# A change to a kernel

A Trainium2 kernel in Tile for eight cores. Each change is traced through the code before it is run; then its result is given, and at the end why.

## The reference

~~~python
import math
import jax, jax.numpy as jnp
from jax import lax
import numpy as np
D_MODEL = 1024
BATCH = 1
SEQ = 512
DEPTH = 1
D_MIX = D_MODEL
D_SSM = D_MIX // 2
D_FNO = D_MIX - D_SSM
SSM_GROUP = 16
N_SSM_GROUPS = D_SSM // SSM_GROUP
SSM_STATE = 64
N_FOURIER_GROUPS = 4
FOURIER_GROUP = D_FNO // N_FOURIER_GROUPS
DT_MIN = 1e-3
DT_MAX = 1e-1
PEER_HEADS = 8
PEER_NKEYS = 128
PEER_EXPERTS = PEER_NKEYS * PEER_NKEYS
PEER_TOPK = 16
PEER_QDIM = 256
PEER_HALF = PEER_QDIM // 2
PEER_BLOCK = 128
RMS_EPS = 1e-6
kernel_name = "hybrid_s5_fnet_peer_encoder_block"
def rmsnorm(x, g):
    xf = x.astype(jnp.float32)
    y = xf * lax.rsqrt(jnp.mean(xf * xf, axis=-1, keepdims=True) + RMS_EPS)
    return (y * g.astype(jnp.float32)).astype(x.dtype)
def _ssm_combine(e_i, e_j):
    a_i, b_i = e_i
    a_j, b_j = e_j
    return a_j * a_i, a_j * b_i + b_j
def s5_scan(u, a_re, a_im, log_step, b_re, b_im, c_re, c_im, reverse):
    f32 = jnp.float32
    lam = lax.complex(a_re.astype(f32), a_im.astype(f32))
    step = jnp.exp(log_step.astype(f32))[:, None]
    lam_bar = jnp.exp(lam * step)
    b = lax.complex(b_re.astype(f32), b_im.astype(f32))
    b_bar = ((lam_bar - 1.0) / lam)[..., None] * b
    c = lax.complex(c_re.astype(f32), c_im.astype(f32))
    bu = jnp.einsum("gpc,bsgc->bsgp", b_bar, u.astype(jnp.complex64))
    a = jnp.broadcast_to(lam_bar, (1, u.shape[1]) + lam_bar.shape)
    _, states = lax.associative_scan(_ssm_combine, (a, bu), axis=1, reverse=reverse)
    return jnp.einsum("gcp,bsgp->bsgc", c, states).real
def token_mixer(h, w_in, ssm_a_re, ssm_a_im, ssm_log_step, ssm_b_re, ssm_b_im,
                ssm_c_re, ssm_c_im, ssm_d, w_glu, w_fourier, w_out):
    bsz, seq, _ = h.shape
    f32 = jnp.float32
    z = h @ w_in
    u = z[..., :D_SSM].astype(f32).reshape(bsz, seq, N_SSM_GROUPS, SSM_GROUP)
    y = (s5_scan(u, ssm_a_re[0], ssm_a_im[0], ssm_log_step[0], ssm_b_re[0], ssm_b_im[0],
                 ssm_c_re[0], ssm_c_im[0], reverse=False)
         + s5_scan(u, ssm_a_re[1], ssm_a_im[1], ssm_log_step[1], ssm_b_re[1], ssm_b_im[1],
                   ssm_c_re[1], ssm_c_im[1], reverse=True)
         + ssm_d.astype(f32) * u)
    y = jax.nn.gelu(y.reshape(bsz, seq, D_SSM), approximate=False)
    y_ssm = (y * jax.nn.sigmoid(y @ w_glu.astype(f32))).astype(h.dtype)
    f = z[..., D_SSM:].astype(f32).reshape(bsz, seq, N_FOURIER_GROUPS, FOURIER_GROUP)
    f = jnp.fft.fft2(f, axes=(1, 3), norm="ortho").real.astype(h.dtype)
    y_fno = jnp.einsum("bsgc,gcd->bsgd", f, w_fourier).reshape(bsz, seq, D_FNO)
    return jnp.concatenate([y_ssm, y_fno], axis=-1) @ w_out
def peer_ffn(h, w_query, sub_keys, expert_u, expert_v):
    bsz, seq, d = h.shape
    tokens = h.reshape(-1, PEER_BLOCK, d)
    def block(xb):
        t = xb.shape[0]
        q = (xb @ w_query).reshape(t, PEER_HEADS, 2, PEER_HALF)
        scores = jnp.einsum("thpd,hpkd->thpk", q, sub_keys).astype(jnp.float32)
        s_val, s_idx = lax.top_k(scores, PEER_TOPK)
        cand = s_val[:, :, 0, :, None] + s_val[:, :, 1, None, :]
        cand_idx = s_idx[:, :, 0, :, None] * PEER_NKEYS + s_idx[:, :, 1, None, :]
        n_cand = PEER_TOPK * PEER_TOPK
        top_val, top_pos = lax.top_k(cand.reshape(t, PEER_HEADS, n_cand), PEER_TOPK)
        expert_idx = jnp.take_along_axis(cand_idx.reshape(t, PEER_HEADS, n_cand), top_pos, axis=-1)
        gate = jax.nn.softmax(top_val, axis=-1)
        u_sel = expert_u[expert_idx]
        v_sel = expert_v[expert_idx]
        pre = jnp.einsum("thkd,td->thk", u_sel, xb).astype(jnp.float32)
        act = (jax.nn.gelu(pre, approximate=False) * gate).astype(xb.dtype)
        return jnp.einsum("thk,thkd->td", act, v_sel)
    return lax.map(block, tokens).reshape(bsz, seq, d)
def setup_float32(seed: int = 0) -> dict:
    key = jax.random.key(0)
    ks = jax.random.split(key, 20)
    nrm = jax.random.normal
    G, P, Cg = N_SSM_GROUPS, SSM_STATE, SSM_GROUP
    n_idx = jnp.arange(P, dtype=jnp.float32)
    x = nrm(ks[0], (BATCH, SEQ, D_MODEL), jnp.float32)
    norm1_g = 1.0 + 0.02 * nrm(ks[1], (DEPTH, D_MODEL), jnp.float32)
    w_in = nrm(ks[2], (DEPTH, D_MODEL, D_MIX), jnp.float32) * D_MODEL ** -0.5
    ssm_a_re = -0.5 + 0.01 * nrm(ks[3], (DEPTH, 2, G, P), jnp.float32)
    ssm_a_im = math.pi * n_idx + 0.01 * nrm(ks[4], (DEPTH, 2, G, P), jnp.float32)
    ssm_log_step = jax.random.uniform(ks[5], (DEPTH, 2, G), jnp.float32,
                                      math.log(DT_MIN), math.log(DT_MAX))
    b_scale = (2.0 * Cg) ** -0.5
    ssm_b_re = nrm(ks[6], (DEPTH, 2, G, P, Cg), jnp.float32) * b_scale
    ssm_b_im = nrm(ks[7], (DEPTH, 2, G, P, Cg), jnp.float32) * b_scale
    c_scale = P ** -0.5
    ssm_c_re = nrm(ks[8], (DEPTH, 2, G, Cg, P), jnp.float32) * c_scale
    ssm_c_im = nrm(ks[9], (DEPTH, 2, G, Cg, P), jnp.float32) * c_scale
    ssm_d = nrm(ks[10], (DEPTH, G, Cg), jnp.float32)
    w_glu = nrm(ks[11], (DEPTH, D_SSM, D_SSM), jnp.float32) * D_SSM ** -0.5
    w_fourier = nrm(ks[12], (DEPTH, N_FOURIER_GROUPS, FOURIER_GROUP, FOURIER_GROUP),
                    jnp.float32) * FOURIER_GROUP ** -0.5
    w_out = nrm(ks[13], (DEPTH, D_MIX, D_MODEL), jnp.float32) * D_MIX ** -0.5
    norm2_g = 1.0 + 0.02 * nrm(ks[14], (DEPTH, D_MODEL), jnp.float32)
    w_query = nrm(ks[15], (DEPTH, D_MODEL, PEER_HEADS * PEER_QDIM), jnp.float32) * D_MODEL ** -0.5
    sub_keys = nrm(ks[16], (DEPTH, PEER_HEADS, 2, PEER_NKEYS, PEER_HALF), jnp.float32) * PEER_HALF ** -0.5
    expert_u = nrm(ks[17], (DEPTH, PEER_EXPERTS, D_MODEL), jnp.float32) * D_MODEL ** -0.5
    expert_v = nrm(ks[18], (DEPTH, PEER_EXPERTS, D_MODEL), jnp.float32) * PEER_HEADS ** -0.5
    final_g = 1.0 + 0.02 * nrm(ks[19], (D_MODEL,), jnp.float32)
    return {"x": x, "norm1_g": norm1_g, "w_in": w_in, "ssm_a_re": ssm_a_re,
            "ssm_a_im": ssm_a_im, "ssm_log_step": ssm_log_step, "ssm_b_re": ssm_b_re,
            "ssm_b_im": ssm_b_im, "ssm_c_re": ssm_c_re, "ssm_c_im": ssm_c_im,
            "ssm_d": ssm_d, "w_glu": w_glu, "w_fourier": w_fourier, "w_out": w_out,
            "norm2_g": norm2_g, "w_query": w_query, "sub_keys": sub_keys,
            "expert_u": expert_u, "expert_v": expert_v, "final_g": final_g}
def reference_float32(x, norm1_g, w_in, ssm_a_re, ssm_a_im, ssm_log_step, ssm_b_re, ssm_b_im,
              ssm_c_re, ssm_c_im, ssm_d, w_glu, w_fourier, w_out, norm2_g, w_query,
              sub_keys, expert_u, expert_v, final_g):
    for layer in range(DEPTH):
        h = rmsnorm(x, norm1_g[layer])
        x = x + token_mixer(h, w_in[layer], ssm_a_re[layer], ssm_a_im[layer],
                            ssm_log_step[layer], ssm_b_re[layer], ssm_b_im[layer],
                            ssm_c_re[layer], ssm_c_im[layer], ssm_d[layer], w_glu[layer],
                            w_fourier[layer], w_out[layer])
        h = rmsnorm(x, norm2_g[layer])
        x = x + peer_ffn(h, w_query[layer], sub_keys[layer], expert_u[layer], expert_v[layer])
    return rmsnorm(x, final_g)
_drawn_inputs = setup_float32
def setup_float32(seed=0):
    import zlib
    import numpy as np
    out = dict(_drawn_inputs(seed))
    spreads = {}
    factors = {'norm1_g': 2.806,
     'ssm_a_re': 64.0,
     'final_g': 8.041,
     'ssm_b_re': 2.685,
     'ssm_b_im': 2.727,
     'ssm_c_re': 2.715,
     'ssm_c_im': 2.677,
     'norm2_g': 4.136}
    for name, (base, spread) in spreads.items():
        noise = np.random.default_rng([zlib.crc32(name.encode()), seed]).standard_normal(out[name].shape)
        drawn = base * np.exp(spread * noise) if base else spread * noise
        out[name] = __import__('jax').numpy.asarray(drawn.astype(out[name].dtype))
    for name, factor in factors.items():
        out[name] = (out[name] * factor).astype(out[name].dtype)
    return out
def setup_inputs():
    return {k: jnp.asarray(v).astype(jnp.bfloat16) for k, v in setup_float32(0).items()}
def reference(**inputs):
    out = reference_float32(**{k: v.astype(jnp.float32) for k, v in inputs.items()})
    return jax.tree.map(lambda v: v.astype(jnp.bfloat16), out)
~~~

## The kernel

This version passes the check below. Parts that the changes do not touch are left out, as marked.

~~~python
import math
import ml_dtypes
import numpy as np
import concourse.bass as bass
from concourse import mybir
A = mybir.AluOpType
AF = mybir.ActivationFunctionType
BF = mybir.dt.bfloat16
F32 = mybir.dt.float32
U32 = mybir.dt.uint32
ET = mybir.EngineType
U16 = mybir.dt.uint16
PSUM = bass.MemoryType.PSUM
G8 = [list(range(8))]
ALL8 = ("core_a", "core_b", "hbm")
MAGIC = 12582912.0
NEG = -3.0e38
SEGS = [(0, 1, 16), (1, 1, 8), (2, 2, 5), (4, 4, 3), (8, 8, 1)]
NCAND = sum(n * m for _, n, m in SEGS)
def input_shard_spec():
    return {
        "x": (None, ALL8, None),
# ... lines 23 to 63 left out
    cf = bo.astype(np.float32)
    return cbf, tab, cf, kidx.astype(bf)
def kernel(tc, ins, outs):
    nc = tc.nc
    V, P, S, T = nc.vector, nc.gpsimd, nc.scalar, nc.tensor
# ... lines 69 to 71 left out
    cf_d = nc.inline_tensor(cf_np, name="c_f")
# ... lines 73 to 75 left out
    SIZE = {BF: 2, F32: 4, U32: 4}
    def bc(ap, dim, shape):
        return ap.unsqueeze(dim).to_broadcast(shape)
    def pe_t(o, i, idn):
        T.transpose(o, i, idn)
    with (
# ... lines 82 to 84 left out
        tc.tile_pool(name="ps", bufs=2, space=PSUM) as pp,
        tc.tile_pool(name="dr", bufs=1, space=bass.MemoryType.DRAM) as dp,
        tc.manual_schedule(engines={ET.PE, ET.Activation, ET.DVE, ET.Pool}),
    ):
        def ps_tp():
            return pp.tile([128, 1024], BF, name="tp", tag="tp")
        def ps_mm():
            return pp.tile([128, 512], F32, name="mm", tag="mm")
        def ps_acc(dt=F32):
            return pp.tile([128, 512 if dt == F32 else 1024], dt, name="acc", tag="acc", bufs=4)
        def warm(n):
            w_ = pp.tile([128, 512], F32, name="wm", tag="tp")
            for _ in range(n):
                T.matmul(w_[:, 0:512], lhsT=ident, rhs=cbf[:, 0:512], start=True, stop=True)
        class Region:
            def __init__(self, off, size):
                self.off, self.end = off, off + size
                self.cur = off
            def tile(self, name, shape, dt=F32):
                n = SIZE[dt]
                for d in shape[1:]:
                    n *= d
                n = (n + 31) // 32 * 32
                assert self.cur + n <= self.end, (name, self.cur + n - self.end)
                t_ = sp.tile(shape, dt, name=name, offset=self.cur)
                self.cur += n
                return t_
            def sub(self, size):
                r = Region(self.cur, size)
                self.cur += size
                assert self.cur <= self.end
                return r
            def again(self):
                return Region(self.off, self.end - self.off)
        class Exchange:
            def __init__(self, outs_, n=1):
                self.cm = tc.collective(replica_groups=G8, shared_outs=[o[:] for o in outs_], sems=n)
                self.cc, self.outs, self.n = self.cm.__enter__(), outs_, []
            def send(self, dst, src, **kw):
                self.n.append(self.cc.remote_dma_broadcast_einops(
                    dst, src, remote_sem=self.cc.sems[len(self.n)], **kw))
            def close(self):
                for sem, n, o in zip(self.cc.sems, self.n, self.outs):
                    self.cc.wait_inc(sem, n, acquire=[o[:]])
                self.cm.__exit__(None, None, None)
        mem = Region(0, 207 * 1024 + 864)
        K = 1024
        cbf = mem.tile("cbf", [128, 820], BF)
        cf = mem.tile("cf", [128, 128])
        pm = mem.tile("pm", [128, 64])
        ck = mem.tile("ck", [128, 328], BF)
        ident = cbf[:, 0:128]
        ut_off = mem.cur
        UT = mem.tile("UT", [128, 8, 2048], BF)
        h2T = mem.tile("h2T", [128, 8, 64], BF)
        x2 = mem.tile("x2", [128, 512])
        gfin = mem.tile("gfin", [64, 256], BF)
        mhalf = mem.tile("mhalf", [128, 4])
        kiota = mem.tile("kiota", [128, 128], U32)
# ... lines 144 to 147 left out
        x2d = dp.tile([64, 1024], F32, name="x2d")
        bm = rH.tile("bm", [128, 4, 2, 2, 128], BF)
        h1x = [rV.tile(f"h1x{i}", [128, 8, 64, 4], BF) for i in range(2)]
        win_s = rV.tile("win_s", [128, 8, 64], BF)
        win_f = rV.tile("win_f", [128, 8, 128], BF)
        winT = rV.tile("winT", [128, 1024], BF)
        W = rV.tile("W", [128, 8, 128], BF)
        rWt = rV.sub(4 * 2304)
        wtmp = [rWt.tile(f"w{i}", [128, 4, 9, 16]) for i in range(4)]
        wc = rV.tile("wc", [128, 4, 2, 8, 16], BF)
        rVa = rV.sub(4 * K + 640)
        rVc = rQ.again()
        U = [rU.tile(f"U{i}", [128, 4, 1024], BF) for i in range(4)]
        wq = rS.tile("wq", [128, 8, 256], BF)
        sk = rS.tile("sk", [128, 2, 128], BF)
        skT = rS.tile("skT", [128, 2, 128], BF)
        wout = rW.tile("wout", [128, 8, 1024], BF)
        wglu = rG.tile("wglu", [128, 4, 512], BF)
        tab = rT.tile("tab", [128, 4, 2, 257], BF)
        mixT = rT.tile("mixT", [128, 8, 64], BF)
        rXa = rX.again()
        rXh = rX.again()
        xo64 = rXh.tile("xo64", [64, 1024], BF)
        h1n = rXh.tile("h1n", [64, 1024], BF)
        h1T = rXh.tile("h1T", [128, 2, 64, 4], BF)
        Wp = rS.again().tile("Wp", [128, 8, 4, 48], BF)
        xown = rM.tile("xown", [128, 512], BF)
        rMr = rM.sub(3 * K + 512)
        rMt = rM.sub(2 * K)
        are = rM.tile("are", [128, 4], BF)
        aim = rM.tile("aim", [128, 4], BF)
        br = rM.tile("br", [128, 2, 4, 16], BF)
        cl = rM.tile("cl", [128, 2, 2, 64], BF)
        dv = rM.tile("dv", [128, 4], BF)
        grow = [rM.tile(f"grow{i}", [8, 128], BF) for i in range(2)]
        g12 = rM.tile("g12", [128, 16], BF)
        g1, g2 = g12[:, 0:8], g12[:, 8:16]
        gf4 = rM.tile("gf4", [4, 256], BF)
        wf_raw = rM.tile("wf_raw", [128, 64], BF)
        ztab = rM.tile("ztab", [128, 2])
        lsr8 = rM.tile("lsr8", [128, 8], BF)
        nc.sync.dma_start(out=xo64[:], in_=x)
        nc.scalar.dma_start(out=lsr8[:], in_=bc(ins["ssm_log_step"][0].rearrange("d g -> (d g)"), 0, [128, 8]))
        nc.gpsimd.dma_start(out=ck[:], in_=ck_d[:])
        for eng, t_, nm in ((nc.sync, aim, "ssm_a_im"), (nc.gpsimd, are, "ssm_a_re")):
            eng.dma_start(
                out=t_[:].rearrange("p (d q) -> p d q", d=2),
                in_=ins[nm][0].rearrange("d (q g) p -> (g p) d q", g=2),
            )
        V.memset(ztab[:], 0.0)
        V.memset(dv[:], 0.0)
        S.activation(ztab[:, 1:2], ztab[:, 0:1], AF.Exp)
        nc.sync.dma_start(out=cbf[:], in_=cbf_d[:])
        nc.gpsimd.dma_start(out=grow[0][:], in_=ins["norm1_g"][0].rearrange("(a p) -> a p", p=128))
        for ri, nm in ((0, "ssm_c_re"), (1, "ssm_c_im")):
            nc.gpsimd.dma_start(out=cl[:, ri, 0, :], in_=ins[nm][0].rearrange("d g c p -> (d g c) p"))
        P.memset(mhalf[:], -0.5)
        epst = rM.tile("epst", [128, 1])
        P.memset(epst[:], 1e-6)
        pid = nc.sync.partition_id()
        w_in = ins["w_in"][0].rearrange("(a p) c -> p a c", p=128)
        gpair = nc.s_assert_within((pid >> 1) * 128 + 512, 512, 896,
                                   skip_runtime_bounds_check_because="pid < 8")
        nc.sync.dma_start(out=win_s[:], in_=w_in[:, :, bass.ds(pid * 64, 64)])
        ex0 = Exchange(h1x, 2)
        for ri, nm in ((0, "ssm_b_re"), (1, "ssm_b_im")):
            nc.sync.dma_start(
                out=br[:, ri].rearrange("p (d q) c -> p d q c", d=2),
                in_=ins[nm][0].rearrange("d (q g) p c -> (g p) d q c", g=2),
            )
        nc.sync.dma_start(out=win_f[:], in_=w_in[:, :, bass.ds(gpair, 128)])
        nc.sync.dma_start(out=wf_raw[:], in_=ins["w_fourier"][0, 0])
        for g in range(2):
            nc.sync.dma_start(out=dv[g * 64:g * 64 + 16], in_=ins["ssm_d"][0].rearrange("g c -> c g"))
        ue = ins["expert_u"][0].rearrange("(b i p) d -> b i p d", p=128, i=4)
        def after(dma, inst):
            tc.add_manual_dep(dma.ins, inst.ins.name,
                              mybir.DependencyInfo(mybir.DependencyClass.Sync, mybir.DependencyReason.DATA),
                              reason="keeps the DMA queues free for an exchange")
        def load_u(b, inst=None, i0=0, i1=4):
            for i in range(i0, i1):
                d_ = nc.sync.dma_start(out=U[b][:, i, :], in_=ue[b, i])
                if inst is not None:
                    after(d_, inst)
        def ut(n):
            tpu_ = ps_acc(BF)
            for a in range(8):
                pe_t(tpu_[:, a * 128:(a + 1) * 128], U[n // 4][:, n % 4, a * 128:(a + 1) * 128], ident)
            return lambda evac: evac(out=UT[:, :, n * 128:(n + 1) * 128],
                                     in_=tpu_[:].rearrange("p (a k) -> p a k", a=8))
        st = rM.tile("st", [128, 4, 2, 64], BF)
        V.memset(bm[:], 0.0)
        V.memset(Wp[:], 0.0)
        V.memset(st[:], 0.0)
        step = rM.tile("step", [128, 4])
        ar = rM.tile("ar", [128, 4])
        at = rM.tile("at", [128, 4])
        den = rM.tile("den", [128, 2, 4])
        tm = rM.tile("tm", [128, 4])
        ari = rM.tile("ari", [128, 2, 4])
        kix = ck[:].rearrange("p (a k) -> p a k", a=4)
        mag = rM.tile("mag", [128, 4, 20])
        junk = rMt.again().tile("junk", [64, 1024], BF)
        s1 = rM.tile("s1", [64, 2])
        r1 = rM.tile("r1", [64, 1])
        S.activation(junk[:, 0:512], xo64[:, 0:512], AF.Square, accum_out=s1[:, 0:1])
        V.scalar_tensor_tensor(out=junk[:, 512:1024], in0=xo64[:, 512:1024], scalar=1.0, in1=xo64[:, 512:1024],
                               op0=A.mult, op1=A.mult, accum_out=s1[:, 1:2])
# ... lines 256 to 258 left out
        V.tensor_scalar(out=r1[:], in0=s1[:, 0:1], scalar1=s1[:, 1:2], scalar2=1.0 / 1024, op0=A.add, op1=A.mult)
        V.tensor_scalar(out=r1[:], in0=r1[:], scalar1=1e-6, scalar2=None, op0=A.add)
        V.tensor_tensor(out=ar[:], in0=are[:], in1=step[:], op=A.mult)
        V.tensor_tensor(out=mag[:], in0=bc(ar[:], 2, [128, 4, 20]), in1=kix[:, :, 0:20], op=A.mult)
        V.scalar_tensor_tensor(out=at[:], in0=aim[:], scalar=1.0 / (2 * math.pi), in1=step[:],
                               op0=A.mult, op1=A.mult)
        S.activation(mag[:], mag[:], AF.Exp)
        S.activation(ztab[:, 1:2], ztab[:, 0:1], AF.Sin)
        def trig(reg, lo_, n):
            an = reg.tile(f"an{n}", [128, 2, 4, n])
            rnd = reg.tile(f"rnd{n}", [128, 2, 4, n])
            return (
                lambda e: e.tensor_tensor(out=an[:, 0], in0=bc(at[:], 2, [128, 4, n]),
                                          in1=kix[:, :, lo_:lo_ + n], op=A.mult),
                lambda e: e.tensor_scalar(out=an[:, 1], in0=an[:, 0], scalar1=0.25, scalar2=None, op0=A.add),
                lambda e: e.tensor_scalar(out=rnd[:], in0=an[:], scalar1=MAGIC, scalar2=MAGIC, op0=A.add,
                                          op1=A.subtract),
                lambda e: e.tensor_tensor(out=an[:], in0=an[:], in1=rnd[:], op=A.subtract),
                lambda dst: S.activation(dst[:], an[:], AF.Sin, scale=6.2831845),
            )
        trs = rM.tile("trs", [128, 2, 4, 18])
        trr = rMr.tile("trr", [128, 2, 4, 64])
        ts_ = trig(rVa.again(), 0, 18)
        tr_ = trig(rVc, 18, 64)
        aord = (0, 1, 4, 5, 2, 3, 6, 7)
        tpg = ps_acc(BF)
        pe_t(tpg[:, 0:8], grow[0][:], ident[0:8, 0:8])
        P.tensor_tensor(out=r1[:], in0=r1[:], in1=mhalf[0:64, 0:1], op=A.pow)
        ts_[0](V)
        V.tensor_scalar(out=h1n[:], in0=xo64[:], scalar1=r1[:], scalar2=None, op0=A.mult)
        ts_[1](V)
        V.tensor_copy(out=g12[:, 0:8], in_=tpg[:, 0:8])
# ... lines 291 to 293 left out
        p1, p2, ws, rbc = [rXa.tile(nm, [128, 4, 2, 64]) for nm in ("p1", "p2", "ws", "rbc")]
        P.tensor_copy(out=rbc[:].rearrange("p a r n -> p a (r n)"), in_=bc(mag[:, :, 19], 2, [128, 4, 128]))
        P.memset(rbc[:, :, :, 0:1], 0.0)
        P.tensor_copy(out=Wp[:, :, :, 16:32], in_=win_s[:].rearrange("p a (x c) -> p a x c", x=4))
        tpi = [ps_tp(), ps_tp()]
        for a in aord:
            o = (a // 4 * 2 + a % 2) * 64
            pe_t(tpi[a % 4 // 2][:, o:o + 64], h1n[:, a * 128:(a + 1) * 128], ident[0:64, 0:64])
        for i in range(2):
            h1dep = V.tensor_tensor(
# ... lines 304 to 310 left out
        V.tensor_tensor(out=den[:, 0], in0=are[:], in1=are[:], op=A.mult)
        V.tensor_tensor(out=tm[:], in0=aim[:], in1=aim[:], op=A.mult)
        V.tensor_tensor(out=den[:, 0], in0=den[:, 0], in1=tm[:], op=A.add)
        V.reciprocal(den[:, 0], den[:, 0])
        V.tensor_tensor(out=ari[:, 0], in0=are[:], in1=den[:, 0], op=A.mult)
        V.tensor_tensor(out=ari[:, 1], in0=aim[:], in1=den[:, 0], op=A.mult)
# ... lines 317 to 320 left out
        tr_[1](P)
        cw_ps = ps_acc()
        cw = rM.tile("cw", [128, 128], BF)
        tpw = [ps_acc(BF), ps_acc(BF)]
        for a in range(8):
            pe_t(tpw[a // 4][:, a % 4 * 128:(a % 4 + 1) * 128], win_f[:, a, :], ident)
        for i in range(2):
            S.copy(out=winT[:, i * 512:(i + 1) * 512], in_=tpw[i][:, 0:512])
        T.matmul(cw_ps[:, 0:64], lhsT=cbf[:, 128:256], rhs=wf_raw[:], start=True, stop=True)
        T.matmul(cw_ps[:, 64:128], lhsT=cbf[:, 256:384], rhs=wf_raw[:], start=True, stop=True)
        S.copy(out=cw[:], in_=cw_ps[:, 0:128])
        tpc = ps_acc(BF)
        for ri in range(2):
            pe_t(tpc[:, ri * 128:(ri + 1) * 128], cl[:, ri].rearrange("p a b -> p (a b)"), ident)
        dgd = rM.tile("dgd", [128, 2, 16], BF)
        for g in range(2):
            d64, d16 = slice(g * 64, g * 64 + 64), slice(g * 64, g * 64 + 16)
            P.tensor_tensor(out=dgd[d64], in0=bc(ident[d64, d16], 1, [64, 2, 16]),
                            in1=bc(dv[d64].rearrange("p (q g) -> p g q", g=2)[:, g], 2, [64, 2, 16]), op=A.mult)
        after(nc.sync.dma_start(out=grow[1][:], in_=ins["norm2_g"][0].rearrange("(a p) -> a p", p=128)), h1dep)
# ... lines 341 to 343 left out
        after(nc.sync.dma_start(out=wglu[:], in_=ins["w_glu"][0].rearrange("(r p) c -> p r c", p=128)), h1dep)
        after(nc.sync.dma_start(out=gf4[:], in_=ins["final_g"].rearrange("(a n) -> a n", n=256)), h1dep)
        def load_w(dst, src, r, inst):
            after(nc.sync.dma_start(out=dst[:, r:r + 2, :], in_=src.rearrange("(a p) c -> p a c", p=128)[:, r:r + 2, :]),
                  inst)
# ... lines 349 to 352 left out
        pw = rM.tile("pw", [128, 2, 4, 18])
        npw = rM.tile("npw", [128, 2, 4, 9])
        V.tensor_tensor(out=pw[:, 1], in0=mag[:, :, 0:18], in1=trs[:, 0], op=A.mult)
        V.tensor_tensor(out=pw[:, 0], in0=mag[:, :, 0:18], in1=trs[:, 1], op=A.mult)
        t1 = rM.tile("t1", [128, 4, 4])
        cc_ = rM.tile("cc_", [128, 3, 4])
        V.tensor_tensor(out=t1[:, 1], in0=pw[:, 1, :, 17], in1=ari[:, 1], op=A.mult)
        V.tensor_tensor(out=t1[:, 3], in0=pw[:, 1, :, 17], in1=ari[:, 0], op=A.mult)
        V.scalar_tensor_tensor(out=t1[:, 0], in0=pw[:, 0, :, 17], scalar=-1.0, in1=ari[:, 0], op0=A.add, op1=A.mult)
        V.scalar_tensor_tensor(out=t1[:, 2], in0=pw[:, 0, :, 17], scalar=-1.0, in1=ari[:, 1], op0=A.add, op1=A.mult)
        V.tensor_tensor(out=cc_[:, 0], in0=t1[:, 0], in1=t1[:, 1], op=A.add)
        V.tensor_tensor(out=cc_[:, 2], in0=t1[:, 3], in1=t1[:, 2], op=A.subtract)
        V.tensor_tensor(out=cc_[:, 1], in0=t1[:, 2], in1=t1[:, 3], op=A.subtract)
        bb = rM.tile("bb", [128, 2, 4, 16])
        tb = rM.tile("tb", [128, 2, 4, 16])
        V.tensor_tensor(out=bb[:], in0=br[:], in1=cc_[:, 0].unsqueeze(1).unsqueeze(3).to_broadcast([128, 2, 4, 16]),
                        op=A.mult)
        V.tensor_tensor(out=tb[:], in0=br[:, ::-1], in1=bc(cc_[:, 1:3], 3, [128, 2, 4, 16]), op=A.mult)
        S.activation(npw[:], pw[:, :, :, 0:9], AF.Copy, scale=-1.0)
        V.tensor_tensor(out=bb[:], in0=bb[:], in1=tb[:], op=A.add)
        rVb = rVa.again()
        csel = rVb.tile("csel", [128, 2, 4, 16])
# ... lines 375 to 380 left out
        def outer(eng, o, scal, mat, n):
            eng.tensor_tensor(
                out=o, in0=bc(scal, 3, [128, 4, n, 16]), in1=bc(mat, 2, [128, 4, n, 16]), op=A.mult
            )
# ... lines 385 to 389 left out
        V.tensor_tensor(out=wc[:, :, 0], in0=w1, in1=w2, op=A.subtract)
        zc = rM.tile("zc", [128, 4, 128], BF)
        uT = rM.tile("uT", [128, 2, 2, 64], BF)
# ... lines 393 to 407 left out
        def bmt(ri, cps):
            tpp = ps_tp()
            for i in range(8):
                dq, lo = i // 2, i % 2
                for g in range(2):
                    sl = slice(g * 64, (g + 1) * 64)
                    pe_t(tpp[sl, i * 64:(i + 1) * 64],
                         wc[sl, dq, ri, lo * 4:lo * 4 + 4, :].rearrange("p t c -> p (t c)"), ident[sl, sl])
            for g in range(2):
                sl = slice(g * 64, (g + 1) * 64)
                cps[g](out=bm[sl, :, ri, :, sl], in_=tpp[sl, 0:512].rearrange("p (a l k) -> p a l k", a=4, l=2))
        bbh = rM.tile("bbh", [128, 2, 4, 16], BF)
        S.copy(out=bbh[:], in_=bb[:])
        tt_ = rMt.again().tile("tt_", [128, 2, 2, 128], BF)
        tr_[2](V)
        V.tensor_tensor(out=wc[:, :, 1], in0=w3, in1=w4, op=A.add)
# ... lines 424 to 428 left out
        clm = rVb.tile("clm", [128, 4, 2, 9, 16], BF)
        rV2 = Region(rQ.off + 8 * K, 9 * K + 256)
        v1, v2, v3, v4 = [rV2.tile(f"v{i}", [128, 4, 9, 16]) for i in range(4)]
# ... lines 432 to 437 left out
        V.tensor_tensor(out=clm[:, 0:2, 0], in0=v1[:, 0:2], in1=v2[:, 0:2], op=A.subtract)
        umm(1, 2, 4)
        S.copy(out=uT[:].rearrange("p q l c -> p (q l c)"), in_=ups[:, 0:256])
        P.tensor_tensor(out=clm[:, :, 1], in0=v3[:], in1=v4[:], op=A.add)
        P.tensor_tensor(out=clm[:, 2:4, 0], in0=v1[:, 2:4], in1=v2[:, 2:4], op=A.subtract)
# ... lines 443 to 461 left out
        def four(tau):
            fs = []
            for cs in range(2):
                fs.append(lambda cs=cs: T.matmul(
                    fps[64:128, 0:257], lhsT=zc[:, tau, cs * 64:(cs + 1) * 64], rhs=tab[:, tau, cs, :],
                    start=tau == 0 and cs == 0, stop=tau == 3 and cs == 1))
                fs.append(lambda cs=cs: T.matmul(
                    fps[0:64, 0:255], lhsT=zn[:, tau, :] if cs else zc[:, tau, 0:64],
                    rhs=tab[:, tau, cs, 255:0:-1], start=tau == 0 and cs == 0, stop=tau == 3 and cs == 1))
            return fs
        zn = rT.tile("zn", [128, 4, 64], BF)
        def zmm(h):
            zcp = ps_acc()
            for m in range(2):
                for n, a in sorted(enumerate(aord), key=lambda p: p[1]):
                    T.matmul(zcp[:, m * 128:(m + 1) * 128],
                             lhsT=h1x[n // 4][:].rearrange("p r t a -> p a (r t)")[:, n % 4, (2 * h + m) * 128:(2 * h + m + 1) * 128],
                             rhs=W[:, a, :], start=a == 0, stop=a == 7)
            def evac():
                zv = zcp[:, 0:256].rearrange("p (t c) -> p t c", t=2)
                S.copy(out=zc[:, 2 * h:2 * h + 2], in_=zv)
                S.activation(zn[:, 2 * h:2 * h + 2], zv[:, :, 64:128], AF.Copy, scale=-1.0)
            return evac
        zev0 = zmm(0)
        zev0()
        zev1 = zmm(1)
        zev1()
        kps = [ps_acc(), ps_acc()]
        for g in range(4):
            q, g2_ = g % 2, g // 2
            sl = slice(g2_ * 64, (g2_ + 1) * 64)
            def lh(d, ri):
                return bbh[sl, ri, 2 * d + q, :]
            def rh(d, ri, k0, k1):
                return clm[sl, 2 * d + q, ri, k0:k1, :].rearrange("p k c -> p (k c)")
            o = kps[g2_][0:16, q * 256:q * 256 + 240]
            for ri in range(2):
# ... lines 499 to 501 left out
            d16 = slice(g2_ * 64, g2_ * 64 + 16)
            T.matmul(o[:, 112:128], lhsT=ident[sl, d16], rhs=dgd[sl, q, :], start=True, stop=False)
            for ri in range(2):
                T.matmul(o[:, 112:128], lhsT=lh(0, ri), rhs=rh(0, ri, 0, 1), start=False, stop=False)
# ... lines 506 to 508 left out
        kb = rVb.tile("kb", [16, 4, 240], BF)
        for g in range(2):
            S.copy(out=kb[:, 2 * g:2 * g + 2], in_=kps[g][0:16, :].rearrange("p (q l) -> p q l", q=2)[:, :, 0:240])
        tpg2 = ps_tp()
        pe_t(tpg2[:, 0:8], grow[1][:], ident[0:8, 0:8])
        S.copy(out=g12[:, 8:16], in_=tpg2[:, 0:8])
        rWm = rWt.again()
        ysb = rWm.tile("ysb", [64, 8, 4, 16], BF)
        mix = rWm.tile("mix", [128, 8, 64], BF)
        tps = [ps_acc(), ps_acc()]
        for lo in range(2):
            for t2 in range(2):
# ... lines 521 to 531 left out
        V.tensor_tensor(out=p1[:], in0=xv4, in1=cosb, op=A.mult)
        V.tensor_tensor(out=p2[:, :, 0, :], in0=xv4[:, :, 1, :], in1=sinr, op=A.mult)
        V.scalar_tensor_tensor(out=p2[:, :, 1, :], in0=xv4[:, :, 0, :], scalar=-1.0, in1=sinr,
                               op0=A.mult, op1=A.mult)
        V.tensor_tensor(out=p1[:], in0=p1[:], in1=p2[:], op=A.add)
        V.tensor_tensor_scan(out=ws[:].rearrange("p a r n -> p (a r n)"),
                             data0=rbc[:].rearrange("p a r n -> p (a r n)"),
                             data1=p1[:].rearrange("p a r n -> p (a r n)"),
                             initial=0.0, op0=A.mult, op1=A.add)
        q1 = p1
        q2 = p2
        V.tensor_tensor(out=q1[:], in0=ws[:], in1=cosb, op=A.mult)
        V.scalar_tensor_tensor(out=q2[:, :, 0, :], in0=ws[:, :, 1, :], scalar=-1.0, in1=sinr,
                               op0=A.mult, op1=A.mult)
        P.tensor_tensor(out=q2[:, :, 1, :], in0=ws[:, :, 0, :], in1=sinr, op=A.mult)
        V.tensor_tensor(out=st[:, 0:2, :, 1:64].rearrange("p a r n -> p (a r) n"),
                        in0=q1[:, 0:2, :, 0:63].rearrange("p a r n -> p (a r) n"),
                        in1=q2[:, 0:2, :, 0:63].rearrange("p a r n -> p (a r) n"), op=A.add)
        V.tensor_tensor(out=st[:, 2:4, :, 62::-1].rearrange("p a r n -> p (a r) n"),
                        in0=q1[:, 2:4, :, 0:63].rearrange("p a r n -> p (a r) n"),
                        in1=q2[:, 2:4, :, 0:63].rearrange("p a r n -> p (a r) n"), op=A.add)
        yps = [ps_mm(), ps_acc()]
        ys, yt = [], []
        for q in range(2):
            for ri in range(2):
                for d in range(2):
                    for g in range(2):
                        gs = slice(g * 64, g * 64 + 64)
                        ys.append(lambda q=q, g=g, gs=gs, d=d, ri=ri: T.matmul(
                            yps[g][0:64, q * 128:(q + 1) * 128], lhsT=st[gs, 2 * d + q, ri, :],
                            rhs=clm[gs, 2 * d + q, ri, 1 - d:9 - d, :].rearrange("p k c -> p (k c)"),
                            start=False, stop=q == 1 and d == 1 and ri == 1))
            for lo in range(2):
                for g in range(2):
                    gs = slice(g * 64, g * 64 + 64)
                    yt.append(lambda q=q, g=g, gs=gs, lo=lo: T.matmul(
                        yps[g][0:64, q * 128:(q + 1) * 128], lhsT=uT[gs, q, lo, :], rhs=tt_[gs, q, lo, :],
                        start=q == 0 and lo == 0, stop=False))
        for f in yt + [ys[i] for q_ in (0, 2) for i in (q_, q_ + 1, q_ + 4, q_ + 5, q_ + 8, q_ + 9, q_ + 12, q_ + 13)]:
            f()
        mixf = mix[64:128].rearrange("p s t -> p (s t)")
        S.copy(out=mixf[:, 0:257], in_=fps[64:128, 0:257])
        V.tensor_copy(out=mixf[:, 257:512], in_=fps[0:64, 0:255])
        for g in range(2):
            S.activation(ysb[:].rearrange("p t (q g) c -> p q g t c", g=2)[:, :, g],
                         yps[g][0:64, 0:256].rearrange("p (q t c) -> p q t c", q=2, t=8), AF.Gelu)
        ut(0)(V.tensor_copy)
        tpy = [ps_tp(), ps_tp()]
        for t in range(8):
            pe_t(tpy[t // 4][0:64, t % 4 * 64:(t % 4 + 1) * 64], ysb[:, t].rearrange("p g c -> p (g c)"), ident[0:64, 0:64])
        mixv = mix[0:64].rearrange("p s (c t) -> p s c t", t=8)
        S.copy(out=mixv[:, :, :, 0:4], in_=tpy[0][0:64, 0:256].rearrange("p (t s c) -> p s c t", t=4, s=8))
        e1dep = V.tensor_copy(out=mixv[:, :, :, 4:8],
                               in_=tpy[1][0:64, 0:256].rearrange("p (t s c) -> p s c t", t=4, s=8))
        ex1.send(mixT[:], mix[:], rearrange="R p S f -> S p R f")
        ex1.close()
        rHa = rH.again()
        h2x = [rHa.tile(f"h2x{i}", [128, 8, 4, 64], BF) for i in range(2)]
        def h2a(a):
            return h2x[a % 4 // 2][:, :, a // 4 * 2 + a % 2, :]
        ut(1)(S.copy)
        ut(2)(V.tensor_copy)
        ut3, ut4 = ut(3), ut(4)
        P.tensor_tensor(out=pm[:], in0=ident[:, 0:64], in1=ident[:, 64:128], op=A.add)
        P.iota(kiota[:], pattern=[[1, 128]], base=0, channel_multiplier=0)
        load_w(wout, ins["w_out"][0], 0, e1dep)
        load_u(1, e1dep, 2)
# ... lines 599 to 603 left out
        sg = rMr2.tile("sg", [128, 4, 64], BF)
        y2 = rMr2.tile("y2", [128, 4, 64], BF)
        f2 = rMr2.tile("f2", [128, 4, 64], BF)
# ... lines 607 to 620 left out
        V.tensor_scalar(out=sg[:], in0=sg[:], scalar1=0.5, scalar2=0.5, op0=A.mult, op1=A.add)
        V.tensor_tensor(out=y2[:], in0=sg[:], in1=y2[:], op=A.mult)
        ops = [ps_mm(), ps_acc()]
        NS = ((0, 256), (256, 512))
        def proj(src, c0, nh):
            for j in (2, 3, 0, 1):
                for dh in range(2):
                    a0, a1 = NS[nh]
                    T.matmul(ops[nh][dh * 64:(dh + 1) * 64, 0:a1 - a0], lhsT=src[:, j, :],
                             rhs=wout[:, c0 + j, dh * 512 + a0:dh * 512 + a1], start=c0 + j == 6, stop=c0 + j == 1)
# ... lines 631 to 634 left out
        s2 = rM.tile("s2", [128, 2])
        jk2 = rMr2.tile("jk2", [128, 512], BF)
        evs = []
        x2b = rMr2.tile("x2b", [128, 512], BF)
        x2g = rMr.again().tile("x2g", [128, 8, 64], BF)
# ... lines 640 to 643 left out
        r2 = rM.tile("r2", [128, 64])
        for nh in range(2):
# ... lines 646 to 648 left out
            V.tensor_copy(out=x2b[:, ns], in_=x2[:, ns])
        evs.append(ut(5))
        for nh in range(2):
            for j in range(2 * nh, 2 * nh + 2):
                pe_t(tph[nh][:, j % 2 * 128:(j % 2 + 1) * 128], x2b[:, j * 128:(j + 1) * 128], ident)
            T.matmul(sps[:, 0:64], lhsT=s2[:, nh:nh + 1].to_broadcast([128, 128]), rhs=pm[:],
                     start=nh == 0, stop=nh == 1)
        evs.append(ut(6))
        S.activation(r2[:], sps[:, 0:64], AF.Sqrt, bias=epst[:], scale=1.0 / 1024)
        for i in range(2):
            V.tensor_tensor(
                out=x2gv[:, i],
                in0=tph[i][:, 0:256].rearrange("p (j h t) -> p h j t", j=2, h=2),
                in1=bc(g2.rearrange("p (h j) -> p h j", h=2)[:, :, 2 * i:2 * i + 2], 3, [128, 2, 2, 64]), op=A.mult)
        gfp = ps_acc()
        T.matmul(gfp[0:64, 0:256], lhsT=cbf[0:4, 624:688], rhs=gf4[:], start=True, stop=True)
        for ev in evs:
            ev(S.copy)
        V.reciprocal(r2[:], r2[:])
        for i in range(2):
            h2dep = V.tensor_tensor(out=h2T[:, 4 * i:4 * i + 4, :], in0=x2g[:, 4 * i:4 * i + 4, :],
                                    in1=bc(r2[:], 1, [128, 4, 64]), op=A.mult)
        for i in range(2):
            ex2.send(h2x[i][:].rearrange("p r a t -> p r (a t)"), h2Tv[:, i].rearrange("p h j t -> p (h j t)"),
                     repeat="R p f -> S p R f")
        ex2.close()
        rLt = Region(rW.off, 32 * K)
        KT = rLt.tile("KT", [128, 3, 64], BF)
        exk = Exchange([KT])
        for r2_ in (2, 6):
            load_w(wq, ins["w_query"][0], r2_, h2dep)
        after(nc.sync.dma_start(out=sk[:], in_=ins["sub_keys"][0, 0].rearrange("b k d -> k b d")), h2dep)
        load_u(2, h2dep, 4)
        load_u(3, h2dep)
        after(nc.sync.dma_start(out=cf[:], in_=cf_d[:]), h2dep)
        for dh in range(2):
            after(nc.sync.dma_start(out=x2d[:, dh * 512:(dh + 1) * 512], in_=x2[dh * 64:(dh + 1) * 64, :]), h2dep)
        Vs = Region(rV.off, 32 * K).tile("Vs", [128, 16, 1024], BF)
        ve = ins["expert_v"][0].rearrange("(i p) d -> i p d", p=128)
        for i in range(16):
            after(nc.sync.dma_start(out=Vs[:, i, :], in_=ve[i]), h2dep)
        for n in range(7, 8 + 4):
            ut(n)(S.copy if n in (7, 10) else V.tensor_copy)
        S.activation(ztab[:, 1:2], ztab[:, 0:1], AF.Gelu)
        S.copy(out=gfin[:], in_=gfp[0:64, 0:256])
        qT = rX.again().tile("qT", [128, 2, 512], BF)
        qps = [ps_mm(), ps_mm()]
        for i in range(2):
            for b in range(2):
# ... lines 698 to 700 left out
                if i == 1 and b == 0:
                    tps_ = ps_tp()
                    for b in range(2):
                        pe_t(tps_[:, b * 128:(b + 1) * 128], sk[:, b, :], ident)
                    V.tensor_copy(out=skT[:].rearrange("p b k -> p (b k)"), in_=tps_[:, 0:256])
        V.tensor_copy(out=qT[:, 0, :], in_=qps[0][:])
        S.copy(out=qT[:, 1, :], in_=qps[1][:])
        ut(12)(S.copy)
        scp = [ps_acc(), ps_acc()]
        for m in range(4):
            for b in range(2):
# ... lines 712 to 714 left out
        iot = rS.again().tile("iot", [128, 128, 16], BF)
# ... lines 716 to 718 left out
        ga = rUa.tile("ga", [128, 16, 512], BF)
        def pre_mm(e):
            pps = ps_acc() if e in (4, 5) else ps_mm()
            for a in range(8):
                T.matmul(pps[:].rearrange("p (r t) -> p r t", r=8), lhsT=UT[:, a, e * 128:(e + 1) * 128],
                         rhs=h2a(a), start=a == 0, stop=a == 7)
            return lambda: S.activation(ga[:, e, :], pps[:], AF.Gelu)
        def pre(e):
            pre_mm(e)()
        def lt(name, shape, dt=F32):
            return rLt.tile(name, shape, dt)
        E = lt("E", [128, 8, 128])
        M = lt("M", [128, 4, 2, 16])
# ... lines 732 to 738 left out
        def top16(n, dst, src, tmp, low):
            for i in range(n):
                V.max(dst(i)[:, 0:8], src(i))
            for i in range(n):
                V.match_replace(tmp(i), dst(i)[:, 0:8], src(i), low)
            for i in range(n):
                V.max(dst(i)[:, 8:16], tmp(i))
        for g0 in (0, 4):
            top16(4, lambda i: M[:, (g0 + i) // 2, i % 2, :], lambda i: E[:, g0 + i, :],
                  lambda i: E2[:, g0 + i, :], NEG)
        iu = lt("iu", [128, 4, 16], U32)
        ju = lt("ju", [128, 4, 16], U32)
        C = lt("C", [128, 4, NCAND])
        C2 = lt("C2", [128, 4, NCAND])
        PL = lt("PL", [128, 4, NCAND], U32)
        V.tensor_scalar(out=iu[:], in0=M[:, :, 0, :].bitcast(U32), scalar1=127, scalar2=22,
                        op0=A.bitwise_and, op1=A.logical_shift_left)
        V.tensor_scalar(out=ju[:], in0=M[:, :, 1, :].bitcast(U32), scalar1=127, scalar2=15,
                        op0=A.bitwise_and, op1=A.logical_shift_left)
        V.tensor_scalar(out=iu[:], in0=iu[:], scalar1=1 << 29, scalar2=None, op0=A.bitwise_or)
# ... lines 759 to 768 left out
        TT = lt("TT", [128, 4, 16])
        top16(4, lambda i: TT[:, i, :], lambda i: C[:, i, :], lambda i: C2[:, i, :], NEG)
        cs_ = [128, 4, NCAND]
        dd = lt("dd", cs_)
# ... lines 773 to 775 left out
        V.tensor_tensor(out=dd[:], in0=C[:], in1=TT[:, :, 0:1].to_broadcast(cs_), op=A.subtract)
# ... lines 777 to 781 left out
        for e in range(3, 7):
            pre(e)
            if e < 6:
                ut(10 + e)(S.copy)
        V.tensor_tensor(out=mk[:], in0=C[:], in1=TT[:, :, 15:16].to_broadcast(cs_), op=A.is_ge)
        V.tensor_tensor(out=dn[:], in0=th[:], in1=mk[:], op=A.mult)
        Z = lt("Z", [128, 4])
# ... lines 789 to 795 left out
        PM = lt("PM", cs_)
        V.tensor_tensor(out=PM[:], in0=PL[:].bitcast(F32), in1=mk[:], op=A.mult)
        L = lt("L", [128, 4, 16])
        top16(4, lambda i: L[:, i, :], lambda i: PM[:, i, :], lambda i: C2[:, i, :], 0.0)
        lu = lt("lu", [128, 3, 64], U32)
        Lu = L[:].bitcast(U32).rearrange("p h k -> p (h k)")
# ... lines 802 to 810 left out
        KL = lt("KL", [16, 8, 3, 64], BF)
        for mp in range(2):
            tpl = ps_tp()
            for m2 in range(2):
                for c in range(3):
                    o = (m2 * 3 + c) * 128
                    pe_t(tpl[0:16, o:o + 128], lbv[:, c, mp * 2 + m2, :], ident)
            (S.copy if mp else V.tensor_copy)(
                out=KL[:, mp * 4:mp * 4 + 4].rearrange("k (m s) c t -> k m c s t", m=2),
                in_=tpl[0:16, 0:768].rearrange("k (m c s t) -> k m c s t", m=2, c=3, s=2))
        exk.send(KT[:].rearrange("p c t -> p (c t)"), KL[:].rearrange("k s c t -> k (s c t)"),
                 rearrange="R k (S f) -> S (R k) f", sizes={"S": 8})
        exk.close()
        pre(7)
        pre(8)
        pre(9)
        act = rUa.tile("act", [128, 4, 16, 128], BF)
        rQa = rQ.again()
        rXb = rX.again()
        ob2 = [lt("ob0", [128, 128, 16], BF), lt("ob1", [128, 128, 16], BF)]
        oa = rX.again().tile("oa", [128, 128, 16], BF)
        og = [Region(rX.off + 4 * K, 4 * K).tile("og0", [128, 128, 16], BF), rQa.tile("og1", [128, 128, 16], BF)]
        shp = [128, 128, 16]
        gr = [rQa.tile(f"gr{k}", [128, 8, 256], BF) for k in range(4)]
        exg = Exchange([gr[0]])
        gs_ = [rQa.tile(f"gs{k}", [128, 128, 16], BF) for k in range(4)]
        def hot(k):
            ob = ob2[k % 2]
            ts = slice(k * 16, (k + 1) * 16)
            V.tensor_tensor(out=ob[:], in0=bc(KT[:, 1, ts], 1, shp), in1=iot[:], op=A.is_equal)
            V.tensor_tensor(out=oa[:], in0=bc(KT[:, 0, ts], 1, shp), in1=iot[:], op=A.is_equal)
            V.tensor_tensor(out=og[k % 2][:], in0=oa[:], in1=bc(KT[:, 2, ts], 1, shp), op=A.mult)
        def gmm(k, half):
            ob = ob2[k % 2]
            for t4 in (half, 2 + half):
                if t4 < 2:
                    gp = ps_acc()[:].rearrange("p (t i) -> p t i", t=4)
                else:
                    gp = pp.tile([128, 4, 128], F32, name="gp", tag="tp")[:]
                for t in range(4):
                    T.matmul(gp[:, t, :], lhsT=ob[:, :, t4 * 4 + t], rhs=og[k % 2][:, :, t4 * 4 + t],
                             start=True, stop=True)
                S.copy(out=gs_[k][:, :, t4 * 4:t4 * 4 + 4], in_=gp.rearrange("p t i -> p i t"))
        def gsend(k):
            nonlocal exg
            exg.send(gr[k][:], gs_[k][:].rearrange("p (s i) t -> p s (i t)", s=8), rearrange="R p S f -> S p R f")
            exg.close()
            if k < 3:
                exg = Exchange([gr[k + 1]])
        def gate_mul(k, e4):
            es = slice(e4 * 4, e4 * 4 + 4)
            V.tensor_tensor(
                out=act[:, k, es].rearrange("p i (r t) -> p i r t", r=8),
                in0=ga[:, es].rearrange("p i (r t) -> p i r t", r=8)[:, :, :, k * 16:(k + 1) * 16],
                in1=gr[k][:].rearrange("p r (i t) -> p i r t", i=16)[:, es], op=A.mult)
        def gates(k):
            gmm(k, 0)
            gmm(k, 1)
            gsend(k)
# ... lines 870 to 888 left out
        parts = [rE.tile(f"part{k}", [128, 1024], BF) for k in range(4)]
        fo_all = [rE.tile(f"fo{k}", [64, 8, 256], BF) for k in range(4)]
        x2f = rE.tile("x2f", [64, 4, 256])
        rF = [rE.sub(1600), rE.sub(1600)]
        red = [rR.tile(f"red{k}", [64, 256], BF) for k in range(4)]
        nc.sync.dma_start(out=x2f[:], in_=x2d[:].rearrange("(k h) (a n) -> (h a) k n", h=16, n=256))
        def vmm(k, vps, e0, e1):
            for e in range(e0, e1):
                for dh in range(2):
                    T.matmul(vps[dh][:], lhsT=act[:, k, e, :],
                             rhs=Vs[:, e, dh * 512:(dh + 1) * 512], start=e == 0, stop=e == 15)
        def reduce_out(k, vps):
            part = parts[k]
            S.copy(out=part[:, 0:512], in_=vps[0][:])
            V.tensor_copy(out=part[:, 512:1024], in_=vps[1][:])
            with tc.collective(replica_groups=G8, shared_outs=[red[k][:]], shared_ins=[part[:]], sems=1) as cc:
                (sem,) = cc.sems
                n = cc.remote_dma_broadcast_einops(
                    red[k][:], part[:], remote_sem=sem, reduce="R (S h) (a n) -> S (h a) n",
                    op=A.add, sizes={"h": 16, "a": 4})
                cc.wait_inc(sem, n, acquire=[red[k][:]], acquire_for_writing=[part[:]])
        def final(k):
            sm = rF[k % 2].again()
            r3 = sm.tile(f"r3{k}", [64, 1], F32)
            fo = sm.tile(f"fo_{k}", [64, 256], BF)
            if k < 3:
                xo = sm.tile(f"xo{k}", [64, 256], F32)[:]
# ... lines 916 to 918 left out
            else:
                xo = yps_[0:64, 0:256]
                xg = sm.tile("xg", [64, 256], F32)
                S.activation(fo[:], xo, AF.Square, accum_out=s3s[k][0:64, :])
                V.tensor_tensor(out=xg[:], in0=xo, in1=gfin[:], op=A.mult)
            fps_ = ps_mm()
            T.matmul(fps_[:, 0:1], lhsT=cf[:], rhs=s3s[k][:], start=True, stop=True)
            S.activation(r3[:], fps_[0:64, 0:1], AF.Sqrt, bias=epst[0:64, :])
            V.reciprocal(r3[:], r3[:])
# ... lines 928 to 933 left out
        def store(k):
            return nc.sync.dma_start(
                out=out.rearrange("(r k h) (a n) -> k (h a) r n", r=8, k=4, n=256)[k], in_=fo_all[k][:])
        S.activation(ztab[:, 1:2], ztab[:, 0:1], AF.Sqrt)
        s3s = [rR.tile(f"s3{k}", [128, 1], F32) for k in range(4)]
# ... lines 939 to 953 left out
        rv = [rHr.tile("rv0", [128, 768], BF), rHr.tile("rv1", [128, 256], BF)]
        ex3 = Exchange([rv[0], fo_all[2], rv[1]], 3)
        part = parts[3]
        idf = rHr.tile("idf", [64, 64])
# ... lines 958 to 960 left out
        def vcol(q, e0, e1):
            c0, c1 = cols[q]
            for e in range(e0, e1):
                T.matmul(vps[q][:, 0:c1 - c0], lhsT=act[:, 3, e, :], rhs=Vs[:, e, c0:c1],
                         start=e == 0, stop=e == 15)
        def vout(q, cp):
            cp(out=part[:, cols[q][0]:cols[q][1]], in_=vps[q][:, 0:cols[q][1] - cols[q][0]])
# ... lines 968 to 996 left out
~~~

## The check

Each version is built for the chip and then run in the instruction-level simulator with its race detector on. The run must end, and the outputs must be finite and agree with the reference within bounds. A version can fail by a data race, a semaphore race, a deadlock, NaN or inf, wrong values, a read of memory that it has not written, or a refusal by the build. The simulator fills memory that was never written with NaN and refuses most reads of bytes that still belong to an earlier tile. Tile gives a tile its slot at its first write; tiles of one tag take their slots in the order in which the code first writes them, while other ready work may be reordered; a deadlock over slots is found when the kernel is built.

## Change 1, to the kernel above

~~~diff
--- before.py
+++ after.py
@@ -202,6 +202,7 @@
         for ri, nm in ((0, "ssm_c_re"), (1, "ssm_c_im")):
             nc.gpsimd.dma_start(out=cl[:, ri, 0, :], in_=ins[nm][0].rearrange("d g c p -> (d g c) p"))
         P.memset(mhalf[:], -0.5)
+        P.tensor_copy(out=cf[:], in_=ident)
         epst = rM.tile("epst", [128, 1])
         P.memset(epst[:], 1e-6)
         pid = nc.sync.partition_id()
@@ -230,11 +231,11 @@
                 if inst is not None:
                     after(d_, inst)
         def ut(n):
-            tpu_ = ps_acc(BF)
-            for a in range(8):
-                pe_t(tpu_[:, a * 128:(a + 1) * 128], U[n // 4][:, n % 4, a * 128:(a + 1) * 128], ident)
-            return lambda evac: evac(out=UT[:, :, n * 128:(n + 1) * 128],
-                                     in_=tpu_[:].rearrange("p (a k) -> p a k", a=8))
+            tpu_ = ps_acc(F32)
+            for a in range(4):
+                pe_t(tpu_[:, a * 128:(a + 1) * 128], U[n // 4][:, n % 4, a * 256:(a + 1) * 256].bitcast(F32), cf[:])
+            return lambda evac: evac(out=UT[:, :, n * 128:(n + 1) * 128].rearrange("p (c s) k -> p c s k", s=2),
+                                     in_=tpu_[:].bitcast(BF).rearrange("p (c k s) -> p c s k", c=4, s=2))
         st = rM.tile("st", [128, 4, 2, 64], BF)
         V.memset(bm[:], 0.0)
         V.memset(Wp[:], 0.0)
@@ -680,7 +681,6 @@
         after(nc.sync.dma_start(out=sk[:], in_=ins["sub_keys"][0, 0].rearrange("b k d -> k b d")), h2dep)
         load_u(2, h2dep, 4)
         load_u(3, h2dep)
-        after(nc.sync.dma_start(out=cf[:], in_=cf_d[:]), h2dep)
         for dh in range(2):
             after(nc.sync.dma_start(out=x2d[:, dh * 512:(dh + 1) * 512], in_=x2[dh * 64:(dh + 1) * 64, :]), h2dep)
         Vs = Region(rV.off, 32 * K).tile("Vs", [128, 16, 1024], BF)
@@ -824,6 +824,7 @@
         pre(7)
         pre(8)
         pre(9)
+        nc.sync.dma_start(out=cf[:], in_=cf_d[:])
         act = rUa.tile("act", [128, 4, 16, 128], BF)
         rQa = rQ.again()
         rXb = rX.again()
~~~

### Trace

1. The hunks in order.
   - Hunk 1 adds `P.tensor_copy(out=cf[:], in_=ident)`: GpSimd, bf16 [128,128] into F32 [128,128], both in SBUF.
   - Hunk 2 rewrites `ut(n)`: tag `acc`, now F32 [128,512]; four transposes of bf16 pairs viewed as F32, identity `cf`; a strided evacuation into `UT[:, :, n*128:(n+1)*128]`.
   - Hunk 3 removes the load of `cf` from `cf_d` that was tied to `h2dep`.
   - Hunk 4 adds that load after `pre(9)`, with no `after`.

2. Hunk 1: who writes the bytes of `ident`? `ident = cbf[:, 0:128]`, and `nc.sync.dma_start(out=cbf[:], in_=cbf_d[:])` stands above the copy, so the copy has a tracked dependency on that DMA. GpSimd may read and write SBUF, and the output dtype is F32 by `cf = mem.tile("cf", [128, 128])`. The copy sits between memsets of `mhalf` and `epst`; neither shares bytes with it. The values 0 and 1 survive the cast. This closes at the `cbf` load.

3. Hunk 2, operands. `U[n // 4][:, n % 4, a*256:(a+1)*256]` is 256 bf16 = 512 bytes, contiguous, starting at 512a bytes in a 2048-byte row; as F32 it is [128,128]. Output slices `tpu_[:, a*128:(a+1)*128]` for a = 0..3 cover 0..511, which is 2048 bytes, one bank. `ps_acc(F32)` gives exactly `512 if dt == F32`. The former tile was 1024 bf16, also 2048 bytes, so the tag's slots do not grow. Input, identity and output are all F32; the Trainium skill's PSUM page says transposes write the input dtype uncast and speaks of fp32 transposes. No legality fault is seen.

4. Could the paired bits become NaN or be lost? In each F32 the odd bf16 supplies sign, exponent and top mantissa. `expert_u` is normal noise scaled by 1/32, so its exponents are nowhere near 255, and no NaN pattern arises. An odd element of exactly zero would make a subnormal, which is rare and would touch one pair only. Whether the simulator keeps subnormals is not stated, and it does not decide anything here.

5. The evacuation. `tpu_[:].bitcast(BF)` is [128,1024], read as `(c k s)` with c=4, k=128, s=2: strides 256, 2, 1. The output view is `(c s) k` with c=4, s=2: 8 planes of 128. Both sides have shape [128,4,2,128]. VectorE and ScalarE may read bf16 from PSUM at a multiple of the element size, and the output is SBUF. So the shapes agree and every byte of the UT block is written once.

6. Which element lands where? Old code: block a covers d = 128a..128a+127, and after the transpose partition p holds d = 128a + p, so `UT[p, a, k] = U[k, 128a + p]`. New code: block c covers d = 256c..256c+255; its F32 column j is the pair d = 256c+2j and 256c+2j+1. After the transpose that pair is in partition j, column k, with s choosing the half. Hence `UT[p, 2c+s, k] = U[k, 256c + 2p + s]`.
   - First plane, a=0 (c=0, s=0): partition 1 holds d=2; before it held d=1.
   - Middle plane, a=3 (c=1, s=1): partition 5 holds d=267; before, 389.
   - Last plane, a=7 (c=3, s=1): partition 0 holds d=769; before, 896.
   The two maps agree only at p=0 for even a and p=127 for odd a, 8 positions of 1024.

7. Does the other operand of the contraction use the new order? `pre_mm` runs `lhsT=UT[:, a, e*128:(e+1)*128]`, `rhs=h2a(a)` and sums over partition p and a. The order of `h2a` comes from `pe_t(tph[nh]..., x2b[:, j*128:(j+1)*128], ident)`: the partition is the offset in a 128-column block j, and the half h comes from the x2 row half, so d = 512h + 128j + p. `h2a(a)` selects `h2x[a % 4 // 2]` and index `a // 4 * 2 + a % 2`, so h = a//4, j = a%4, and d = 128a + p. The gain agrees: `g12[:, 8:16]` comes from `norm2_g` as `(a p)`.

8. Does any hunk permute `x2b`, `g2`, `h2T` or `h2x`? None does. The definition of `x2gv` is left out, but the diff does not alter it, and with the old UT order the contraction was right. Thus step 7's pairing is broken: plane 0, partition 1 multiplies U's d=2 by h's d=1. All sixteen blocks of `UT` pass through `ut`, so every expert is affected. `ga` is then Gelu of sums of mismatched products, finite but unrelated to `pre`.

9. How large is the effect? Query scores and gates come from `wq` and `sk`, which are unchanged, so the selection stays right; only the activations `ga` are wrong. They enter `act`, then `vmm`, and the result is added to x2. `norm2_g` is scaled by 4.136, so `pre` has a spread near 4, and the mixture with `expert_v` of spread 8^-0.5 is of the order of the residual itself. The error is not a rounding difference.

10. Hunks 3 and 4: can `cf` hold the wrong matrix at a reader? The last transposes are `ut(10 + e)(S.copy)` with e = 3, 4, 5, that is n = 13, 14, 15, before `pre(7)`. The new DMA follows in code, so overwriting `cf` depends on those PE reads and on the GpSimd write. The printed reader, `T.matmul(fps_[:, 0:1], lhsT=cf[:], ...)` in `final`, comes later and depends on the DMA. Without `after` the DMA lacks only its tie to `h2dep`; Tile's access tracking on `cf` still orders it. The DMA's predecessors need nothing from it, so no waiting cycle appears.

11. Weighing: buffers, banks, slots and ordering all close. The permuted model dimension of `UT` against the unchanged `h2a` is certain on every schedule and yields finite numbers. The forecast is that the build and run finish and the comparison finds wrong values.

Verdict before the run: it gives wrong values (chance of passing: 3 in 100).

### Result

The version gave wrong values.

~~~text
AssertionError: relative error 6.502837e-01 > 2e-2
assert 0.6502836752638963 < 0.02
~~~

## Trying a fix

Steps 6 to 8 found this: the relative error 0.6503 against 2e-2 is `UT` in pair order meeting `h2a` in block order. One repair is to give `x2b`'s transposes, `g2` and `wq`'s rows the pair order, `wq`'s too because the query projection likely contracts the same `h2a`.

~~~diff
--- before.py
+++ after.py
@@ -339,5 +339,6 @@
             P.tensor_tensor(out=dgd[d64], in0=bc(ident[d64, d16], 1, [64, 2, 16]),
                             in1=bc(dv[d64].rearrange("p (q g) -> p g q", g=2)[:, g], 2, [64, 2, 16]), op=A.mult)
-        after(nc.sync.dma_start(out=grow[1][:], in_=ins["norm2_g"][0].rearrange("(a p) -> a p", p=128)), h1dep)
+        after(nc.sync.dma_start(out=g2.rearrange("p (a s) -> p a s", s=2),
+                                in_=ins["norm2_g"][0].rearrange("(a p s) -> p a s", p=128, s=2)), h1dep)
         for i in range(4):
             after(nc.sync.dma_start(out=tab[:, i], in_=tab_d[:, i]), h1dep)
@@ -346,6 +347,9 @@
         after(nc.sync.dma_start(out=gf4[:], in_=ins["final_g"].rearrange("(a n) -> a n", n=256)), h1dep)
         def load_w(dst, src, r, inst):
-            after(nc.sync.dma_start(out=dst[:, r:r + 2, :], in_=src.rearrange("(a p) c -> p a c", p=128)[:, r:r + 2, :]),
-                  inst)
+            if dst is wq:
+                rows = src.rearrange("(a p s) c -> a p s c", p=128, s=2)[r // 2]
+            else:
+                rows = src.rearrange("(a p) c -> p a c", p=128)[:, r:r + 2, :]
+            after(nc.sync.dma_start(out=dst[:, r:r + 2, :], in_=rows), inst)
         for r2_ in (4, 6, 2):
             load_w(wout, ins["w_out"][0], r2_, h1dep)
@@ -511,7 +515,4 @@
         for g in range(2):
             S.copy(out=kb[:, 2 * g:2 * g + 2], in_=kps[g][0:16, :].rearrange("p (q l) -> p q l", q=2)[:, :, 0:240])
-        tpg2 = ps_tp()
-        pe_t(tpg2[:, 0:8], grow[1][:], ident[0:8, 0:8])
-        S.copy(out=g12[:, 8:16], in_=tpg2[:, 0:8])
         rWm = rWt.again()
         ysb = rWm.tile("ysb", [64, 8, 4, 16], BF)
@@ -652,5 +653,6 @@
         for nh in range(2):
             for j in range(2 * nh, 2 * nh + 2):
-                pe_t(tph[nh][:, j % 2 * 128:(j % 2 + 1) * 128], x2b[:, j * 128:(j + 1) * 128], ident)
+                pe_t(tph[nh][:, j % 2 * 128:(j % 2 + 1) * 128],
+                     x2b[:].rearrange("p (b n s) -> p b s n", b=2, s=2)[:, j // 2, j % 2], ident)
             T.matmul(sps[:, 0:64], lhsT=s2[:, nh:nh + 1].to_broadcast([128, 128]), rhs=pm[:],
                      start=nh == 0, stop=nh == 1)
~~~

Plane 2c+s, partition p now means d = 256c + 2p + s in `UT`, `h2a`, `g2` and `wq`, so both contractions pair equal indices; `wout` keeps its order. Each `x2b` slice stays inside the half just written. Risks: a left-out load of `wq` outside `load_w`, an odd `r`, another use of `grow[1]`, and the short runs of the gain DMA. The printed calls, with `r` 2 and 6, make these unlikely. Chance of passing: 82 in 100.

The patched version passed the check.

The pass bears out that `UT` and `x2b` now share one order, with `wq` loaded to match; no hunk was tested alone, and the patched version was not run on a chip. It does not show that `g2` has that order, as the try says. The gain DMA writes a view of shape [128, 4, 2] from a source of shape [4, 128, 2], since its source pattern is `(a p s) -> a p s` and not `(a p s) -> p a s`. If the elements are paired in the order in which each side is walked, `g2[p, 2a + s]` receives element 8p + 2a + s of `norm2_g` and not 256a + 2p + s. The gains differ from each other by only about 2 parts in 100, so the bound of the check is weak evidence on their order; the source should be written `(a p s) -> p a s`, which was not run. The patch cures the mismatch of `UT` and `h2a` and keeps the FP32 transposes. It gives up the PE transpose of the gain for a DMA of short runs and leaves `grow[1]` unused. The `wq` hunk guessed at left-out loads and matmuls. Another place to mend is `load_u`, with interleaved columns.

## Why change 1 failed

The deciding rule comes from the code: both operands of a contraction must carry the same index on the same partition and plane. No skill page is needed for it. Before the change, contiguous blocks of 128 columns on both sides protected these lines.

A chip executing these operands would form the same mismatched products, so it would be harmed as well (not run).

The trace in hindsight. The forecast was right. Steps 6 and 7 decided it, and their examples and count hold when recounted. Step 8 rested on the left-out definition of `x2gv`, inferring its order from the earlier passing version; the patched version, which leaves that definition alone and carries the pair order through it, bears that out. Step 9's size was an estimate, and the result confirms that the error is far beyond rounding. The run reached the comparison of values, so the doubts about legality, slots and deadlock did not stop it. The patched version keeps the FP32 transposes and passes, so subnormals did no harm beyond the bounds on these inputs; their treatment in step 4 stays open.

To carry over. When a transpose moves bf16 pairs as FP32, write out the source column for each partition and plane, and compare it with the order in which the other matmul operand was laid out; matching shapes do not show matching contraction indices.
